# A change to a kernel

A Trainium2 kernel in raw Bass. Each change is traced through the code before it is run; then its result is given, and at the end why.

## The inputs

From the reference program:

~~~python
D_MODEL = 1024
BATCH = 1
SEQ = 512
DEPTH = 2
GRID_W = 64
CTX_LEN = 256
ROPE_BASE = 10000.0
ALPHA = (2 * DEPTH) ** 0.25
BETA = (8 * DEPTH) ** -0.25
N_EVEN = (DEPTH + 1) // 2
N_ODD = DEPTH // 2
Q_BLOCK = 128
EPS = 1e-5
NEG = -1e30
H_MLA = 8
MLA_NOPE = 64
MLA_ROPE = 32
MLA_V = 64
MLA_Q_LORA = 384
MLA_KV_LORA = 256
H_RET = 4
RET_DK = 128
RET_DV = 128
RET_CHUNK = 128
AB_IN = MLA_Q_LORA + MLA_KV_LORA + MLA_ROPE + 2 * H_RET * RET_DK + 2 * H_RET * RET_DV
AB_MIX = H_MLA * MLA_V + H_RET * RET_DV
H_M = 8
M_DK = 64
M_DV = 128
M_CHUNK = 64
CONV_W = 3
M_IN = 2 * H_M * M_DK + 2 * H_M * M_DV + 4 * H_M
M_MIX = H_M * M_DV
D_FF = -(-8 * D_MODEL // (3 * 256)) * 256
kernel_name = 'hybrid_mla_retention_mlstm_dit'
_drawn_inputs = setup_inputs
def setup_inputs(seed: int = 0) -> dict:
    key = jax.random.key(seed)
    ks = jax.random.split(key, 24)
    f32 = jnp.float32
    D = D_MODEL
    def nrm(k, shape, s):
        return s * jax.random.normal(k, shape, f32)
    ret_base = jnp.log1p(-(2.0 ** (-5.0 - jnp.arange(H_RET, dtype=f32))))
    f_lin = jnp.linspace(3.0, 6.0, H_M, dtype=f32)
    zeros_h = jnp.zeros((H_M,), f32)
    gate_base = jnp.stack([zeros_h, f_lin, zeros_h, f_lin])
    return {
        'x': nrm(ks[0], (BATCH, SEQ, D), 1.0),
        'c': nrm(ks[1], (BATCH, D), 1.0),
        'ctx': nrm(ks[2], (BATCH, CTX_LEN, D), 1.0),
        'c_ctx': nrm(ks[3], (D,), 1.0),
        'mod_w': nrm(ks[4], (DEPTH, D, 6 * D), 0.5 * D ** -0.5),
        'mod_b': nrm(ks[5], (DEPTH, 6 * D), 0.02),
        'ln_g': 1.0 + nrm(ks[6], (DEPTH, 2, D), 0.02),
        'ln_b': nrm(ks[7], (DEPTH, 2, D), 0.02),
        'ffn_w_in': nrm(ks[8], (DEPTH, D, 2 * D_FF), D ** -0.5),
        'ffn_w_out': nrm(ks[9], (DEPTH, D_FF, D), BETA * D_FF ** -0.5),
        'ab_w_in': nrm(ks[10], (N_EVEN, D, AB_IN), D ** -0.5),
        'mla_q_norm': 1.0 + nrm(ks[11], (N_EVEN, MLA_Q_LORA), 0.02),
        'mla_w_uq': nrm(ks[12], (N_EVEN, MLA_Q_LORA, H_MLA * (MLA_NOPE + MLA_ROPE)), MLA_Q_LORA ** -0.5),
        'mla_kv_norm': 1.0 + nrm(ks[13], (N_EVEN, MLA_KV_LORA), 0.02),
        'mla_w_ukv': nrm(ks[14], (N_EVEN, MLA_KV_LORA, H_MLA * (MLA_NOPE + MLA_V)), MLA_KV_LORA ** -0.5),
        'ret_log_decay': ret_base * (1.0 + nrm(ks[15], (N_EVEN, 2, H_RET), 0.05)),
        'ab_w_out': nrm(ks[16], (N_EVEN, AB_MIX, D), BETA * AB_MIX ** -0.5),
        'm_w_in': nrm(ks[17], (N_ODD, D, M_IN), D ** -0.5),
        'm_conv_w': nrm(ks[18], (N_ODD, CONV_W, 2 * H_M * M_DK), CONV_W ** -0.5),
        'm_conv_b': nrm(ks[19], (N_ODD, 2 * H_M * M_DK), 0.02),
        'm_gate_b': gate_base[None] + nrm(ks[20], (N_ODD, 4, H_M), 0.1),
        'm_norm_g': 1.0 + nrm(ks[21], (N_ODD, M_MIX), 0.02),
        'm_w_out': nrm(ks[22], (N_ODD, M_MIX, D), BETA * M_MIX ** -0.5),
    }
def setup_inputs(seed=0):
    import zlib
    import numpy as np
    out = dict(_drawn_inputs(seed))
    spreads = {}
    factors = {'ctx': 3.534,
     'c_ctx': 2.898,
     'mod_b': 4.931,
     'mla_q_norm': 8.0,
     'mla_w_uq': 8.0,
     'mla_kv_norm': 8.0,
     'mla_w_ukv': 3.29,
     'ret_log_decay': 3.245,
     'm_conv_b': 8.0,
     'm_norm_g': 8.0}
    for name, (base, spread) in spreads.items():
        noise = np.random.default_rng([zlib.crc32(name.encode()), seed]).standard_normal(out[name].shape)
        drawn = base * np.exp(spread * noise) if base else spread * noise
        out[name] = __import__('jax').numpy.asarray(drawn.astype(out[name].dtype))
    for name, factor in factors.items():
        out[name] = (out[name] * factor).astype(out[name].dtype)
    return out
~~~

## The kernel

This version passes the check below. Parts that the changes do not touch are left out, as marked.

~~~python
from contextlib import ExitStack
import numpy as np
import concourse.bass as bass
from concourse import mybir
F32 = mybir.dt.float32
F32R = mybir.dt.float32r
ALU = mybir.AluOpType
ACT = mybir.ActivationFunctionType
AX = mybir.AxisListType
P = 128
D = 1024
KD = D // P
LAT, CTX = 512, 256
T = LAT + CTX
TT = T // P
LT = LAT // P
# ... lines 17 to 22 left out
DQ = NOPE + ROPE
# ... lines 24 to 27 left out
D_FF = -(-8 * D // (3 * 256)) * 256
# ... lines 29 to 31 left out
UNIT = 1024
# ... lines 33 to 42 left out
V_QN, V_KVN, V_CW, V_CB, V_NG = 80, 83, 85, 109, 117
# ... lines 44 to 47 left out
K_ID, K_ONE, K_RR, K_RM = 0, 128, 256, 384
# ... lines 49 to 87 left out
def build(nc, x, c, ctx, c_ctx, mod_w, mod_b, ln_g, ln_b, ffn_w_in, ffn_w_out, ab_w_in, mla_q_norm, mla_w_uq,
# ... lines 89 to 91 left out
    def sb(name, shape, dt=F32, at=None):
        return (at or es).enter_context(nc.sbuf_tensor(name, shape, dt))
    def under(*specs):
        st = ExitStack()
        r = [sb(name, shape, dt, at=st) for name, shape, dt in specs]
        st.close()
        return r if len(r) > 1 else r[0]
# ... lines 99 to 101 left out
    ident, ones = kc[:, K_ID:K_ID + P], kc[:, K_ONE:K_ONE + P]
    rot_ret, rot_mla = kc[:, K_RR:K_RR + P], kc[:, K_RM:K_RM + P]
    selx = under(("selx", [P, KD, T], F32R))
    xT = sb("xT", [P, KD, T])
    ring = sb("ring", [P, RING, UNIT])
    vcol = sb("vcol", [P, P])
# ... lines 108 to 110 left out
    mrow = sb("mrow", [2, D])
# ... lines 112 to 115 left out
    _, u0 = under(("u0_pad", [P, 4 * T], F32), ("u0", [P, 2, T], F32R))
    _, nx, whi1 = under(("nx_pad", [P, 2 * LAT], F32), ("nx", [P, 2, LAT], F32R), ("whi1", [P, 2, UNIT], F32R))
# ... lines 118 to 122 left out
    ph = phase()
    xin = sb("xin", [P, TT, D], at=ph)
# ... lines 125 to 128 left out
    hx = under(("hx", [P, 2, KD, T], F32R))
    hx_raw = under(("hx_raw", [P, 2, KD, T], F32))
# ... lines 131 to 133 left out
    kh, mtmp = under(("kh", [P, H_MLA, T], F32), ("mtmp", [P, LAT], F32))
# ... lines 135 to 140 left out
    wsp_in0 = under(("wsp_in0", [P, 2, 2, UNIT], F32R))
# ... lines 142 to 144 left out
    ph = phase()
# ... lines 146 to 161 left out
    ph = phase()
    _, wsp_out0 = under(("wsp_out0_pad", [P, 320], F32), ("wsp_out0", [P, 2, 2, UNIT], F32R))
    qh = sb("qh", [P, H_MLA, T], at=ph)
    att = sb("att", [P, TT, H_MLA * MLA_V], at=ph)
    pa, qrope = lnbuf[:, 0:2, :], lnbuf[:, 4:6, :]
    Q_ROPE, Q_NOPE, KV_NOPE, KV_V = 0, H_MLA * ROPE, 0, H_MLA * NOPE
    QG = P // ROPE
    paT = sb("paT", [P, 2, T], at=ph)
    NI = H_MLA * TT
    nmx = sb("nmx", [P, NI], at=ph)
    den = sb("den", [P, 2, NI], at=ph)
# ... lines 173 to 179 stand in the diff
    mk = sb("mk", [P, H_M // 2, T], at=m1)
    wgr, wgf, wg, selr = under(("wgr", [P, KD, 4 * H_M], F32), ("wgf", [P, KD, P], F32), ("wg", [P, 2, KD, P], F32R),
                               ("selr", [P, SEL_W], F32))
    mv = sb("mv", [P, TT, H_M, M_DV + 1], at=m1)
# ... lines 184 to 189 stand in the diff
    fcol = sb("fcol", [P, 2, LT, H_M], at=m1)
    negm = lnbuf[:, :, :].rearrange("p a t -> p (a t)")[:, 0:2 * LAT].rearrange("p (d t) -> p d t", d=2)
    ph = phase()
    wlo1 = sb("wlo1", [P, 2, UNIT], F32R, at=ph)
    gb = sb("gb", [P, 1], at=ph)
    qr = under(("qr", [P, 2, LAT], F32))
    cpad = sb("cpad", [P, 2, T + 4], at=ph)
    cacc = sb("cacc", [P, 2, T + 2], at=ph)
    li = sb("li", [P, 2, T], at=ph)
    lf = sb("lf", [P, 2, T], at=ph)
    gt = sb("gt", [P, 2, T], at=ph)
    gbc = sb("gbc", [P, 2, T], at=ph)
    wr = lf
    qx = sb("qx", [P, 2, LAT], F32R, at=ph)
    ph.close()
    ph = phase()
    _, wsp_out1 = under(("wsp_out1_pad", [P, 816], F32), ("wsp_out1", [P, 2, 2, UNIT], F32R))
    pe_ = sb("pe", [P, 2, 2, 2, LAT], at=ph)
    kw = sb("kw", [P, 2, 2, TT, P], at=ph)
    stt_ = sb("states", [P, 2, 2, LT, M_DV + 1], at=ph)
    hbt = sb("hbt", [P, 2, 2, 2, M_DV], at=ph)
    dab = sb("dab", [P, 2, 2, 2], at=ph)
    dcol = sb("dcol", [P, 2, 2, LT], at=ph)
    mst = sb("mst", [P, LT * H_M, 6], at=ph)
    mmv = sb("mmv", [P, LT * H_M, 2], at=ph)
    mrs = sb("mrs", [P, LT * H_M], at=ph)
    ph.close()
    m1.close()
    ph = phase()
    hhi = sb("hhi", [P, KD, T], F32R, at=ph)
    hlo_raw = under(("hlo_raw", [P, KD, T], F32))
    hlo = sb("hlo", [P, KD, T], F32R, at=ph)
    ZW = T + 4
    uhi, ulo = under(("uhi", [P, 8, T], F32R), ("ulo", [P, 8, T], F32R))
    zhi, zlo = sb("zhi", [P, KD, ZW], F32R, at=ph), sb("zlo", [P, KD, ZW], F32R, at=ph)
    wsplit = sb("wsplit", [P, RING, 2, UNIT], F32R, at=ph)
    sg = sb("sg", [P, 2, T], at=ph)
    hu = sb("hu", [P, 2, T], at=ph)
    late_c = sb("late_c", [P, 2, 2, 4], at=ph)
    ph.close()
# ... lines 230 to 233 left out
    ph = phase()
    orow = sb("orow", [P, LT, D], at=ph)
    ph.close()
    PS = [es.enter_context(nc.psum_tensor(f"ps{i}", [P, 1024], F32)) for i in range(4)]
    def half(i):
        return PS[i // 2][:, 512 * (i % 2):512 * (i % 2) + 512]
    N_IN0, N_OUT, N_FFN, N_IN1 = 22, KD, sum(2 * nj + KD for _, nj in THIRDS), 24
# ... lines 241 to 248 left out
    for stage, count in STAGES:
        NB[stage], UB[stage], SB[stage] = len(freed_by), u, v
        for _ in range(count):
# ... lines 252 to 259 left out
    for stage, _ in STAGES:
# ... lines 261 to 266 left out
    NT = (T, LAT)
    SEGS = (((0, LAT, 0), (LAT, T, 1)), ((0, LAT, 0),))
    ALL_SEGS = SEGS[0]
# ... lines 270 to 292 left out
    oT_mm, oT_hi, oT_ev, z_ev = sem("oT_mm"), sem("oT_hi"), sem("oT_ev"), sem("z_ev")
# ... lines 294 to 300 left out
    m_o, m_num, mvar, mrstd, mn_done = (sem(s) for s in ("m_o", "m_num", "mvar", "mrstd", "mn_done"))
# ... lines 302 to 310 left out
    NP = H_M // 2
# ... lines 312 to 318 left out
        return PS[2 + i % 2]
    M_SCALE, R_SCALE, A_SCALE = M_DK ** -0.5, RET_D ** -0.5, DQ ** -0.5
    N_ATT = H_MLA * TT
    MLA = [("q_rope", g) for g in range(H_MLA // QG)] + [(kind, i) for kind in ("q_nope", "k_nope") for i in range(H_MLA // 2)] \
        + [("values", i) for i in range(TT // 2)]
    M_MOD = 5
    def mla_pair(m):
        return PS[(0, 2, 1)[m % 3]]
    def op_pair(i):
        return PS[i % 4]
    def ln_pairs(i):
        return (PS[0], PS[1]) if i % 2 else (PS[2], PS[3])
# ... lines 331 to 336 stand in the diff
    @block.sync
    def _(sp):
        def unit(n, dst, src):
            sp.dma_start(dst, src).then_inc(landed[n % RING], 16)
        def slot_free(n):
            if n >= RING:
                direct, i = freed_by[n - RING]
                sp.wait_ge(unit_done if direct else lo_made, i + 1)
        def mod_units(l, g):
            for k in range(KD):
                n = NB[f"mod{l}{g}"] + k
                slot_free(n)
                unit(n, ring[:, n % RING, :], mod_w[l, k * P:(k + 1) * P, g * D:(g + 1) * D])
# ... lines 350 to 441 left out
    def _(pe):
# ... lines 443 to 446 left out
        pe.transpose(half(0)[:, 0:96], brow[0:96, :], ident[0:96, 0:96])
        pe.transpose(half(1)[:, 0:V_ROWS], vrow[0:V_ROWS, :], ident[0:V_ROWS, 0:V_ROWS]).then_inc(vec_T, 1)
# ... lines 449 to 465 left out
        def mod_columns(l, g, pair):
            pe.wait_ge(mod_row, MOD_AT[l, g])
            for b in range(KD):
                mm = pe.transpose(pair[:, 2 * b:2 * b + 2], mrow[0:2, b * P:(b + 1) * P], ident[0:2, 0:2])
# ... lines 470 to 473 left out
        for k in range(KD):
# ... lines 475 to 477 left out
            for t in range(TT):
                mm = pe.transpose(PS[b][:, t * P:(t + 1) * P], xin[:, t, k * P:(k + 1) * P], ident)
# ... lines 480 to 496 left out
        def project(dst, w_hi, w_lo, h_hi, h_lo, first, last, segs):
            for w, h, st, sp_ in ((w_hi, h_hi, first, False), (w_hi, h_lo, False, False), (w_lo, h_hi, False, last)):
                for a, b, _ in segs:
                    mm = pe.matmul(dst[:, a:b], w, h[:, a:b], start=st, stop=sp_)
            return mm
        def rotate(r, bank, mat, src, lo, hi, done, evac):
            if r >= 2:
                pe.wait_ge(evac, r - 1)
            pe.matmul(bank[lo:hi, :], mat[lo:hi, lo:hi], src, start=True, stop=True).then_inc(done, 1)
        def rms_sums(first, count):
            for c in range(first, first + count):
                for a, b, _ in ALL_SEGS:
# ... lines 509 to 514 left out
        def feature_chunk(f, ks):
            hi = DQ if f == 5 else P
            split_unit("in0", f)
            for k in ks:
                if f < 2:
                    pe.wait_ge(input_lo, k + 1)
                w_hi, w_lo = (wsp_in0[:, a, f % 2, k * P:k * P + hi] for a in range(2))
                mm = project(PS[f % 3][0:hi, :], w_hi, w_lo, hx[:, 0, k, :], hx[:, 1, k, :], k == 0, k == KD - 1, ALL_SEGS)
# ... lines 523 to 551 left out
        def token_major(stage, i0, banks, wsp, h_hi, h_lo, ready):
            for q in range(4):
                i = i0 + q
                split_unit(stage, i)
                for k in (2 * q, 2 * q + 1):
                    w_hi, w_lo = (wsp[a][:, i % 2, 512 * (k % 2):512 * (k % 2) + 512] for a in range(2))
                    for t, b in banks:
# ... lines 559 to 561 left out
                        mm = three(half(b), ((h_hi[:, k, cols], w_hi), (h_lo[:, k, cols], w_lo)), k == 0, k == KD - 1)
                mm.then_inc(unit_done, 1)
        in0_parts = ((wsp_in0[:, 0], wsp_in0[:, 1]), hx[:, 0], hx[:, 1])
# ... lines 565 to 573 left out
        def ret_scores(h):
            pe.wait_ge(rope_done, 6 + h)
            for i, (j, seg) in enumerate(RET_TILES):
# ... lines 577 to 581 left out
                a, b, _ = ALL_SEGS[seg]
# ... lines 583 to 615 left out
        for m, (kind, i) in enumerate(MLA):
# ... lines 617 to 631 left out
            else:
                nk, k0 = (KKV, KQ) if kind == "k_nope" else (KQ, 0)
                for k in range(nk):
                    w, c0 = {"q_rope": (wuq, Q_ROPE), "q_nope": (wuq, Q_NOPE), "k_nope": (wukv, KV_NOPE)}[kind]
                    w = w[:, k, c0 + i * P:c0 + (i + 1) * P]
                    for a, b, _ in ALL_SEGS:
# ... lines 638 to 651 left out
        def att_scores(it):
# ... lines 653 to 660 left out
            for a, b, _ in (ALL_SEGS if t < LT else ALL_SEGS[1:]):
                mm = pe.matmul(PS[it % 2][:, a:b], qh[0:DQ, h, t * P:(t + 1) * P], kh[0:DQ, h, a:b], start=True, stop=True)
            mm.then_inc(att_s, 1)
        def att_transpose(it):
# ... lines 665 to 669 left out
            for j in range(0 if t < LT else LT, TT):
                mm = pe.transpose(PS[2][:, j * P:(j + 1) * P], pa[:, it % 2, j * P:(j + 1) * P], ident)
# ... lines 672 to 685 left out
        for i in range(N_ATT + 2):
            if i < N_ATT:
                att_scores(i)
            if i >= 2:
                att_values(i - 2)
            if 1 <= i <= N_ATT:
                att_transpose(i - 1)
            q, k = divmod(i - ATT_MOD_FIRST, ATT_MOD_STEP)
            if 0 <= q < len(ATT_MODS):
                if k == 0:
                    pe.wait_ge(mod_ev, MOD_AT[ATT_MODS[q - 1] if q else (0, 2)])
                if k < KD:
# ... lines 698 to 719 stand in the diff
                for k in range(KD):
# ... lines 721 to 727 stand in the diff
            mod_rows(*first, PS[2], 0, 3)
            ln_sums(i)
            mod_rows(*first, PS[2], 3, KD)
            if second:
                pe.wait_ge(z_ev, z)
                mod_rows(*second, PS[3], 0, 3)
            mod_columns(*first, PS[2])
            if second:
                mod_rows(*second, PS[3], 3, KD)
                mod_columns(*second, PS[3])
            pe.wait_ge(mod_ev, MOD_AT[second or first])
        def ln_sums(i):
            l = i // 2
            for q, (src, ready, count) in enumerate(((s1, ln_sum1, i + 1), (s2, ln_sum2, KD * (i + 1)))):
                pe.wait_ge(ready, count)
                for a, b, _ in SEGS[l]:
                    mm = pe.matmul(ln_pairs(i)[q][:, a:b], ones, src[:, a:b], start=True, stop=True)
                mm.then_inc(ln_mm, 1)
        def ffn(l):
            U, J = FB[l], JB[l]
            z0 = ZB[l] + KD
            for third, (j0, nj) in enumerate(THIRDS):
                def tile(s, k, hi, lo, last):
                    return project(PS[s], w_part(s, 0)[:, k * P:(k + 1) * P], w_part(s, 1)[:, k * P:(k + 1) * P], hi, lo, k == 0, last, SEGS[l])
# ... lines 752 to 800 left out
                with pe.Fori(0, 2) as it:
                    for s in range(4):
                        if s < 2:
                            pe.wait_ge(h_done, J + nj - 1 + s + H_CREDIT)
                        pe.wait_ge(z_ev, it * 4 + (z0 + KD * third + s - 3))
                        pe.wait_ge(lo_made, it * 4 + (U + s + 1))
                        for k in range(nj):
                            if s == 0:
                                pe.wait_ge(ulo_done, J + k + 1)
                            mm = tile(s, k, *hidden(third, k), k == nj - 1)
                        mm.then_inc(ffn_tile, 1)
                U += KD
# ... lines 813 to 819 stand in the diff
            w_hi, w_lo = (w[:, f % 2, k * P:(k + 1) * P] for w in (whi1, wlo1))
            return project(PS[f % 3], w_hi, w_lo, hT1[:, k, :], hlo1[:, k, :], k == 0, k == KD - 1,
                           ALL_SEGS if f >= 4 else ALL_SEGS[:1])
        pe.wait_ge(gate_w, 6)
        for k in range(KD + 2 * LAG):
            if k < KD:
                pe.wait_ge(input_lo, 2 * KD + k + 1)
                mm = project(PS[3], wg[:, 0, k, :], wg[:, 1, k, :], hT1[:, k, :], hlo1[:, k, :], k == 0, k == KD - 1, ALL_SEGS)
                if k == KD - 1:
                    mm.then_inc(gate_mm, 1)
            for f, kf in ((0, k - LAG), (1, k - 2 * LAG)):
                if 0 <= kf < KD:
# ... lines 832 to 843 left out
        in1_parts = ((whi1, wlo1), hT1, hlo1)
# ... lines 845 to 847 left out
        for d in range(2):
            for t in range(LT):
                at = (d * LT + t) * H_M
                pe.transpose(half(7)[:, at:at + H_M], li[0:H_M, d, t * P:(t + 1) * P], ident[0:H_M, 0:H_M])
        pe.wait_ge(floor_ok, 1)
        for d in range(2):
            for t in range(LT):
                at = (2 * LT + d * LT + t) * H_M
                pe.transpose(half(7)[:, at:at + H_M], gbc[0:H_M, d, t * P:(t + 1) * P], ident[0:H_M, 0:H_M])
        pe.wait_ge(wr_exp, 1)
        for d in range(2):
            for t in range(TT):
                at = (4 * LT + d * TT + t) * H_M
                mm = pe.transpose(half(7)[:, at:at + H_M], wr[0:H_M, d, t * P:(t + 1) * P], ident[0:H_M, 0:H_M])
# ... lines 862 to 865 left out
        for k in range(KD):
            split_unit("in1", 16 + k)
            for b in (4, 5, 6, 7, 0, 1, 2, 3):
# ... lines 869 to 871 left out
                mm = three(half(b), ((hT1[:, k, cols], whi1[:, k % 2, c0:c0 + 512]), (hlo1[:, k, cols], wlo1[:, k % 2, c0:c0 + 512])),
                           k == 0, k == KD - 1)
            mm.then_inc(unit_done, 1)
        def key_rows(p):
# ... lines 876 to 880 left out
            for t in range(TT):
                mm = pe.transpose(PS[1][:, t * P:(t + 1) * P], mk[:, p, t * P:(t + 1) * P], ident)
# ... lines 883 to 951 left out
        for p in range(1, NP + 1):
            i = LT * (p - 1)
            if p < NP:
                key_rows(p)
                max_rows(p, 0)
            m_values(i)
            if p < NP:
                query_rows(p)
                max_rows(p, 1)
            m_values(i + 1)
            if p < NP:
                m_scores(p)
            m_values(i + 2)
# ... lines 965 to 971 stand in the diff
        for k in range(KD):
            pe.wait_ge(x_new, k + 1)
            for t in range(LT):
                mm = pe.transpose(PS[t][:, k * P:(k + 1) * P], xT[:, k, t * P:(t + 1) * P], ident)
                if k == KD - 1:
                    mm.then_inc(out_mm, 1)
    @block.scalar
    def _(act):
        steps = 0
        def step(ins):
            nonlocal steps
# ... lines 983 to 985 left out
        rows = [(c[0], V_C, 8), (c_ctx, V_CC, 8), (ln_g.rearrange("l s n -> (l s n)"), V_LG, 32),
                (ln_b.rearrange("l s n -> (l s n)"), V_LB, 32), (mla_q_norm[0], V_QN, KQ), (mla_kv_norm[0], V_KVN, KKV),
                (m_conv_w[0].rearrange("w n -> (w n)"), V_CW, 24), (m_conv_b[0], V_CB, 8), (m_norm_g[0], V_NG, 8)]
        act.dma_start(kc[:, :], consts[:, 0:K_BASE]).then_inc(consts_in, 16)
        for src, at, nr in rows:
# ... lines 991 to 997 left out
        act.activation(scol[:, :], vcol[:, V_C:V_C + 16], ACT.Silu).then_inc(scol_ok, 1)
        def split_high(stage, i, w_hi, width=UNIT):
# ... lines 1000 to 1003 left out
            act.activation(w_hi[:, i % 2, :], ring[:, n % RING, :], ACT.Copy).then_inc(hi_made, 1)
        def next_input(i, hi, raw, scale, bias, ready, first, split=None):
            segs = ALL_SEGS if i < 3 else SEGS[1]
            split_after = {0: (0, 1), 2: (6, 7)}.get(i)
            for k in range(KD):
                act.wait_ge(ready, first + k + 1)
                for a, b, v in segs:
                    ins = act.activation(raw[:, k, a:b], xT[:, k, a:b], ACT.Identity, bias=bias(k, v), scale=scale(k, v))
                ins.then_inc(input_full, 1)
                act.wait_ge(input_full, KD * i + k + 1)
                act.activation(hi[:, k, 0:b], raw[:, k, 0:b], ACT.Copy).then_inc(input_hi, 1)
# ... lines 1015 to 1019 left out
        next_input(0, hx[:, 0], hx_raw[:, 1], lambda k, v: modc[:, 0, 1, k, v:v + 1], lambda k, v: modc[:, 0, 0, k, v:v + 1],
                   xT_ev, 0,
                   lambda i: split_high("in0", i, wsp_in0[:, 0]))
        def strips(h):
            b, lgf, lgb = h % 2, h, H_RET + h
            act.wait_ge(strip_in, 2 * h + 1)
            act.activation(strip[:, b, 0:REL_W], strip[:, b, 0:REL_W], ACT.Exp, scale=lgc[:, 0, lgf:lgf + 1])
            act.activation(strip[:, b, REL_W:], rel[:, 0:S2_W], ACT.Exp, scale=lgc[:, 0, lgf:lgf + 1], bias=lgc[:, 2, lgf:lgf + 1])
            act.activation(stripb, stripb, ACT.Exp, scale=lgc[:, 1, lgb:lgb + 1]).then_inc(strip_exp, 1)
            act.wait_ge(strip_in, 2 * h + 2)
            act.activation(stripb[:, 0:S2_W], rel[:, 0:S2_W], ACT.Exp, scale=lgc[:, 1, lgb:lgb + 1],
                           bias=lgc[:, 3, lgb:lgb + 1]).then_inc(strip_exp, 1)
        def inverse_rms(i, k):
            act.wait_ge(rms_mm, i + 1)
            act.activation(rms[:, i, :], PS[3][:, 0:T], ACT.Ln, scale=1.0 / (k * P), bias=epsc[:, :]).then_inc(rms_ln, 1)
            act.wait_ge(rms_ln, i + 1)
            act.activation(rms[:, i, :], rms[:, i, :], ACT.Exp, scale=-0.5).then_inc(rms_ready, 1)
        act.wait_ge(eps_ok, 1)
        for f in range(NF):
# ... lines 1039 to 1049 left out
            act.activation(dst, src, ACT.Copy).then_inc(ip_ev, 1)
# ... lines 1051 to 1059 left out
        for i in range(3):
            act.activation(rv[:, 2 * i:2 * i + 2, :], PS[i][:, :].rearrange("p (t d) -> p t d", t=2), ACT.Copy).then_inc(ip_ev, 1)
# ... lines 1062 to 1066 left out
        def ret_copy(h):
            act.wait_ge(ret_o, h + 1)
            for seg, (a, b) in enumerate(((0, LT), (LT, TT))):
                ins = act.activation(rv[:, a:b, h * RET_D:(h + 1) * RET_D],
                                     half(4 + 2 * (h % 2) + seg)[:, 0:(b - a) * P].rearrange("p (t d) -> p t d", d=P), ACT.Copy)
# ... lines 1072 to 1078 left out
        for m, (kind, i) in enumerate(MLA):
            if m == 3:
                act.wait_ge(ret_var, 1)
                step(act.activation(rrs[:, :], rmv[:, :, 1], ACT.Ln, bias=epsc[:, :]))
                act.activation(rrs[:, :], rrs[:, :], ACT.Exp, scale=-0.5).then_inc(ret_rstd, 1)
            act.wait_ge(mp_mm, m + 1)
            pair = mla_pair(m)
            if kind == "q_rope":
                ins = act.activation(qrope[:, i, :], pair[:, 0:T], ACT.Copy, scale=A_SCALE)
            elif kind == "values":
                ins = act.activation(va[:, 2 * i:2 * i + 2, :], pair[:, :].rearrange("p (t d) -> p t d", t=2), ACT.Copy)
            else:
                dst, scale = (qh, A_SCALE) if kind == "q_nope" else (kh, 1.0)
                for j in range(2):
                    ins = act.activation(dst[0:NOPE, 2 * i + j, :], pair[NOPE * j:NOPE * (j + 1), 0:T], ACT.Copy, scale=scale)
# ... lines 1094 to 1101 left out
        def att_copy(it):
# ... lines 1103 to 1105 left out
            act.activation(paT[:, it % 2, 0:LAT], PS[2][:, 0:LAT], ACT.Copy).then_inc(att_tA, 1)
# ... lines 1107 to 1111 left out
        def ln_square(i, m):
# ... lines 1113 to 1117 left out
            act.activation(sq[:, m % 2, 0:NT[l]], xT[:, m, 0:NT[l]], ACT.Square).then_inc(ln_sq, 1)
        def layer_norm(i):
            l, nt = i // 2, NT[i // 2]
# ... lines 1121 to 1123 left out
            act.activation(lnm[:, 0:nt], sums, ACT.Copy, scale=1.0 / D)
            act.activation(s1[:, 0:nt], sums, ACT.Square, scale=1.0 / D).then_inc(ln_mean, 1)
            act.wait_ge(ln_var, i + 1)
            step(act.activation(lnr[:, 0:nt], s2[:, 0:nt], ACT.Ln))
            act.activation(lnr[:, 0:nt], lnr[:, 0:nt], ACT.Exp, scale=-0.5).then_inc(ln_rstd, 1)
        def from_norm(i, hi, raw, split):
            act.wait_ge(gains_ok, i + 1)
            next_input(i + 1, hi, raw, lambda k, v: gain[:, i, 0, k, v:v + 1], lambda k, v: gain[:, i, 1, k, v:v + 1],
                       ln_norm, KD * i, split)
        def late_high(l, m):
            act.wait_ge(z_ev, ZB[l] + m + 1)
            for a, b, v in SEGS[l]:
                ins = act.activation(zhi[:, m, a:b], xT[:, m, a:b], ACT.Copy, scale=gain[:, 2 * l, 0, m, v:v + 1])
            ins.then_inc(z_hi, 1)
        def ffn_split(l, u, s, width, n_of):
            act.wait_ge(landed[(NB[f"ffn{l}"] + s) % RING], n_of)
            if not isinstance(u, int) or u - 3 + TILE_CREDIT > 0:
                act.wait_ge(ffn_tile, u + (TILE_CREDIT - 3))
# ... lines 1142 to 1157 stand in the diff
                    split_high(f"out{l}", m + 2, w_hi)
                else:
                    ffn_split_static(l, m + 2 - KD, UNIT)
                if m == 0:
                    act.wait_ge(gains_ok, 2 * l + 1)
                late_high(l, m)
                ln_square(2 * l, m)
            act.wait_ge(unit_done, UB[f"out{l}"] + KD)
            ffn_split_static(l, 2, UNIT)
            ffn_split_static(l, 3, UNIT)
            layer_norm(2 * l)
        def ffn(l):
            nt, first = NT[l], NB[f"ffn{l}"]
# ... lines 1171 to 1174 left out
            def late_silu(j):
                act.wait_ge(late_gate, 2 * l + j + 1)
                for a, b, v in SEGS[l]:
                    ins = act.activation(sg[:, j, a:b], sg[:, j, a:b], ACT.Silu, bias=late_c[:, j, 1, 2 * v + 1:2 * v + 2])
                ins.then_inc(silu_done, 1)
            def late_u(j):
                act.wait_ge(h_done, JB[l] + j + 1 + H_CREDIT)
                act.activation(hidden(0, j)[0][:, 0:nt], hu[:, j, 0:nt], ACT.Copy).then_inc(uhi_done, 1)
# ... lines 1183 to 1193 left out
            for third, (j0, nj) in enumerate(THIRDS):
# ... lines 1195 to 1198 left out
                def high(it, jj):
# ... lines 1200 to 1202 left out
                    act.activation(dst, hu[:, jj, 0:nt], ACT.Copy).then_inc(uhi_done, 1)
# ... lines 1204 to 1213 left out
                        v = V + 4 * last + 2 * jj + q + 2
                        split_static(v, UNIT if jj == 0 else nj * P)
                    silu(last, jj)
                    high(last, jj)
                V += 2 * nj
                for m in range(KD):
                    if m + 2 < KD:
                        split_static(V + m + 2, nj * P)
                    elif third < 2:
                        split_static(V + m + 2, UNIT)
                    if third == 2:
                        ln_square(2 * l + 1, m)
# ... lines 1226 to 1232 stand in the diff
        for g in range(4):
            act.dma_start(gb[32 * g:32 * g + H_M, :], m_gate_b[0, g].unsqueeze(1)).then_inc(gate_in, 16)
        act.dma_start(selr[0:NROW, :], consts[0:NROW, K_SEL:K_SEL + SEL_W]).then_inc(gate_in, 16)
        from_norm(1, hT1, hlo1_raw, lambda i: split_high("in1", i, whi1))
        act.wait_ge(gate_in, 16 * 6)
        split_high("in1", 2, whi1)
        act.wait_ge(gate_mm, 1)
        for g, dst in enumerate((li, gt, li, gt)):
            act.activation(dst[0:H_M, g // 2, :], PS[3][32 * g:32 * g + H_M, 0:T], ACT.Identity,
                           bias=gb[32 * g:32 * g + H_M, :]).then_inc(gate_ev, 1)
        def conv_in(f):
            if f >= 2:
# ... lines 1245 to 1250 left out
            ins = act.activation(cpad[:, f % 2, 1:1 + LAT], PS[f % 3][:, 0:LAT], ACT.Copy)
            if f >= 4:
                ins = act.activation(cpad[:, f % 2, LAT + 3:T + 3], PS[f % 3][:, LAT:T], ACT.Copy)
            ins.then_inc(f_ev, 1)
        def conv_out(f):
            act.wait_ge(conv_done, f + 1)
            bias = vcol[:, V_CB + f:V_CB + f + 1]
# ... lines 1258 to 1274 left out
        act.activation(gbc[0:H_M, :, 0:LAT], gbc[0:H_M, :, 0:LAT], ACT.Exp, scale=-1.0).then_inc(floor_ok, 1)
# ... lines 1276 to 1282 left out
        act.activation(qx[0:H_M, :, :], qr[0:H_M, :, :], ACT.Copy).then_inc(qx_hi, 1)
        act.wait_ge(rows_ok, 1)
        act.activation(nx[0:H_M, :, :], negm[0:H_M, :, :], ACT.Copy).then_inc(nx_hi, 1)
        act.activation(selx[0:NROW, 0:SEL_W // (T - LAT), LAT:T], selr[0:NROW, :].rearrange("p (k n) -> p k n", n=T - LAT),
                       ACT.Copy).then_inc(sel_ok, 1)
        pairs = ((0, 1, 2), (3, 0, 1))
        for g in range(2):
            for i in range(10 + 4 * g, 14 + 4 * g):
                split_high("in1", i, whi1)
            for i, b in enumerate(pairs[g]):
                for q in range(2):
                    ins = act.activation(mv[:, 2 * i + q, 4 * g:4 * g + 4, 0:M_DV],
                                         half(2 * b + q).rearrange("p (h d) -> p h d", h=4), ACT.Copy)
# ... lines 1296 to 1299 left out
        for t in (2, 3, 0, 1):
            act.activation(mo[:, t, :], PS[t][:, :], ACT.Sigmoid).then_inc(vg_ev, 1)
        act.wait_ge(tr_ev, 3)
        def m_inverse_std(i):
# ... lines 1304 to 1306 left out
            act.activation(mrs[:, cols], mrs[:, cols], ACT.Exp, scale=-0.5).then_inc(mrstd, 1)
# ... lines 1308 to 1313 left out
                for c in range(LT):
                    cols = slice(c * P, (c + 1) * P)
                    ins = act.activation(pe_[:, p % 2, b, d, cols], half(d)[:, cols], ACT.Exp, bias=acol[:, d, c, h:h + 1])
                ins.then_inc(mexp, 1)
        m_exps(0, 0)
        m_exps(0, 1)
        for p in range(1, NP + 1):
            i = LT * (p - 1)
            if p < NP:
                m_exps(p, 0)
            if p >= 2:
                m_inverse_std(p - 2)
# ... lines 1326 to 1332 stand in the diff
            g, b = V_LG + KD * 3 + k, V_LB + KD * 3 + k
            act.activation(xT[:, k, 0:LAT], xT[:, k, 0:LAT], ACT.Identity, bias=vcol[:, b:b + 1],
                           scale=vcol[:, g:g + 1]).then_inc(x_new, 1)
        for t in (0, 2):
            act.wait_ge(out_mm, t + 1)
            act.activation(orow[:, t, :], PS[t][:, :], ACT.Copy).then_inc(out_ev[t % 2], 1)
    @block.vector
    def _(dve):
        steps = 0
        def step(ins):
            nonlocal steps
            steps += 1
# ... lines 1345 to 1351 left out
        dve.tensor_copy(vcol[:, 0:V_ROWS], half(1)[:, 0:V_ROWS]).then_inc(vec_ev, 1)
# ... lines 1353 to 1381 left out
        def low_chunk(i, k, hi, lo, raw):
            n = T if i < 3 else LAT
            dve.wait_ge(input_hi, KD * i + k + 1)
            dve.tensor_tensor(lo[:, k, 0:n], raw[:, k, 0:n], hi[:, k, 0:n].bitcast(F32), ALU.subtract).then_inc(input_lo, 1)
        for k in range(KD):
            low_chunk(0, k, hx[:, 0], hx[:, 1], hx_raw[:, 1])
        def gains(i):
            l, g0 = ((0, 3), (1, 0), (1, 3))[i]
            for v in range(2):
                sc, sh = modc[:, l, g0 + 1, :, v], modc[:, l, g0, :, v]
                dve.tensor_tensor(gain[:, i, 0, :, v], sc, vcol[:, V_LG + KD * i:V_LG + KD * (i + 1)], ALU.mult)
                step(dve.tensor_tensor(gain[:, i, 1, :, v], sc, vcol[:, V_LB + KD * i:V_LB + KD * (i + 1)], ALU.mult))
                ins = dve.tensor_tensor(gain[:, i, 1, :, v], gain[:, i, 1, :, v], sh, ALU.add)
            ins.then_inc(gains_ok, 1)
        dve.tensor_scalar(again[:, :], vcol[:, V_LG:V_LG + 64], ALPHA, None, ALU.mult)
# ... lines 1397 to 1400 left out
        for c in range(KQ + KKV):
            i = 0 if c < KQ else 1
            dve.wait_ge(rms_ready, i + 1)
            dve.scalar_tensor_tensor(cqkv[:, c, :], cqkv[:, c, :], vcol[:, V_QN + c:V_QN + c + 1], rms[:, i, :],
                                     ALU.mult, ALU.mult).then_inc(cq_norm, 1)
        def rope(r, bank, X, tab, tmp, lo, hi, mm, ev, done):
            dve.wait_ge(mm, r + 1)
            dve.tensor_tensor(tmp[lo:hi, :], bank[lo:hi, :], tab[lo:hi, 1, :], ALU.mult).then_inc(ev, 1)
            step(dve.tensor_tensor(X, X, tab[lo:hi, 0, :], ALU.mult))
            dve.tensor_tensor(X, X, tmp[lo:hi, :], ALU.add).then_inc(done, 1)
# ... lines 1411 to 1439 left out
        def ret_weigh(h):
            if h >= 2:
                dve.wait_ge(ret_o, h - 1)
            for i, (j, seg) in enumerate(RET_TILES):
                s = 8 * h + i
                dve.wait_ge(ret_s, s + 1)
                a, b, _ = ALL_SEGS[seg]
# ... lines 1447 to 1524 left out
        def z_update(l, g, m, pair):
            for a, b, v in SEGS[l]:
# ... lines 1527 to 1529 left out
        def ln_sum(i, m, z):
            nt = NT[i // 2]
# ... lines 1532 to 1540 left out
        def layer_norm(i, parts=None, mod=None, mod2=None, between=None):
            nt = NT[i // 2]
            dve.wait_ge(ln_mm, 2 * i + 2)
            dve.wait_ge(ln_mean, i + 1)
            step(dve.scalar_tensor_tensor(s2[:, 0:nt], ln_pairs(i)[1][:, 0:nt], 1.0 / D, s1[:, 0:nt], ALU.mult, ALU.subtract))
# ... lines 1546 to 1574 left out
        def late_low(l, m):
            dve.wait_ge(z_hi, KD * l + m + 1)
            for a, b, v in SEGS[l]:
# ... lines 1578 to 1580 left out
        def late_tile(l, j, g, dst):
            nt, nc_ = NT[l], 2 * (2 - l)
# ... lines 1583 to 1589 left out
            dve.wait_ge(ffn_tile, FT[l] + 2 * j + 2 + TILE_CREDIT)
            late_tile(l, j, 1, sg[:, j, :]).then_inc(late_gate, 1)
        def late_values(l, j):
            dve.wait_ge(uhi_done, JB[l] + j - 1 + U_CREDIT)
            step(late_tile(l, j, 0, hu[:, j, :]))
        def late_product(l, j):
            dve.wait_ge(silu_done, JB[l] + j + 1)
            for a, b, v in SEGS[l]:
                ins = dve.scalar_tensor_tensor(hu[:, j, a:b], hu[:, j, a:b], late_c[:, j, 0, 2 * v + 1:2 * v + 2], sg[:, j, a:b],
                                               ALU.add, ALU.mult)
            ins.then_inc(h_done, 1)
        def late_rest(l, j):
# ... lines 1602 to 1616 stand in the diff
                g_at, b_at = NT[l] + 2 * v, NT[l] + 2 * v + 1
                g_, b_ = gain[:, 2 * l, 0, :, v], gain[:, 2 * l, 1, :, v]
                step(dve.tensor_scalar(zhi[:, :, g_at], g_, -1.0, None, ALU.mult))
                step(dve.tensor_copy(zhi[:, :, b_at], b_))
                dve.scalar_tensor_tensor(zlo[:, :, g_at], g_, -1.0, zhi[:, :, g_at].bitcast(F32), ALU.mult, ALU.subtract)
                ins = dve.tensor_tensor(zlo[:, :, b_at], b_, zhi[:, :, b_at].bitcast(F32), ALU.subtract)
            ins.then_inc(z_cols, 1)
            for m in range(KD):
                dve.wait_ge(unit_done, UB[f"out{l}"] + m + 1)
                dve.wait_ge(xa_done, KD * 2 * l + m + 1)
                z_update(l, 2, m, op_pair(m))
                if m >= 1:
                    late_low(l, m - 1)
                    ln_sum(2 * l, m - 1, ZB[l] + m)
            late_low(l, KD - 1)
            ln_sum(2 * l, KD - 1, ZB[l] + KD)
            parts = {3: late_gates, 4: late_values, 5: late_product, 7: late_rest}
            layer_norm(2 * l, (hhi, hlo, hlo_raw), between=lambda k: parts[k](l, 0) if k in parts else None)
            for part in (late_gates, late_values, late_product, late_rest):
                part(l, 1)
        def ffn(l):
            nt = NT[l]
            V, J, z0 = 0, JB[l], ZB[l] + KD
            for third, (j0, nj) in enumerate(THIRDS):
                with dve.Fori(0 if third else 1, nj // 2) as it:
                    for jj in range(2):
# ... lines 1643 to 1647 left out
                        hi = uhi[:, bass.ds(j, 1), 0:nt].rearrange("p a t -> p (a t)")
                        lo = ulo[:, bass.ds(j, 1), 0:nt].rearrange("p a t -> p (a t)")
                        dve.tensor_tensor(lo, hu[:, jj, 0:nt], hi.bitcast(F32), ALU.subtract).then_inc(ulo_done, 1)
# ... lines 1651 to 1653 left out
                    if third == 0:
                        dve.wait_ge(xa_done, KD * (2 * l + 1) + m + 1)
                    else:
                        dve.wait_ge(z_ev, z0 + KD * (third - 1) + m + 1)
                    z_update(l, 5, m, PS[m % 4])
                    if third == 2 and m >= 1:
                        ln_sum(2 * l + 1, m - 1, z0 + 2 * KD + m)
                V += KD
                J += nj
            ln_sum(2 * l + 1, KD - 1, z0 + 3 * KD)
            if l == 0:
# ... lines 1665 to 1671 stand in the diff
        dve.scalar_tensor_tensor(g_, z_, -1.0, z_, ALU.mult, ALU.min).then_inc(ls_in, 1)
        def conv(f):
            w = LAT if f < 4 else T + 2
            dve.wait_ge(f_ev, f + 1)
            if f >= 2:
                dve.wait_ge(silu_ev, f - 1)
            y = cacc[:, f % 2, 0:w]
            def tap(i):
                return vcol[:, V_CW + 8 * i + f:V_CW + 8 * i + f + 1]
            step(dve.tensor_scalar(y, cpad[:, f % 2, 1:1 + w], tap(1), None, ALU.mult))
            step(dve.scalar_tensor_tensor(y, cpad[:, f % 2, 0:w], tap(0), y, ALU.mult, ALU.add))
# ... lines 1683 to 1770 left out
        def m_denominators(i):
# ... lines 1772 to 1783 left out
            for b in range(2):
                at = 512 * b + M_DV + 1
                cols_ = slice((2 * p + b) * M_DV, (2 * p + b + 1) * M_DV)
                ins = dve.scalar_tensor_tensor(hb[:, c, cols_], out_bank(i)[:, at:at + M_DV], dd[:, b, 1:2], hbt[:, i % 2, b, 0, :],
                                               ALU.mult, ALU.add)
            ins.then_inc(m_num, 1)
        def m_stats(i):
            p, c = divmod(i, LT)
            dve.wait_ge(m_num, i + 1)
            for h in (2 * p, 2 * p + 1):
                ins = dve.bn_stats(mst[:, h * LT + c, :], hb[:, c, h * M_DV:(h + 1) * M_DV])
# ... lines 1795 to 1803 left out
        for p in range(1, NP + 1):
            i = LT * (p - 1)
            if p < NP:
# ... lines 1807 to 1811 left out
            if p < NP:
# ... lines 1813 to 1815 left out
            if p < NP:
# ... lines 1817 to 1819 left out
            if p < NP:
                m_states(p)
            m_denominators(i + 3)
            m_stats(i + 2)
        step(m_stats(LT * NP - 1))
        m_aggregate(NP - 1)
        dve.wait_ge(mrstd, NP)
        for h in (H_M - 2, H_M - 1):
            for t in range(LT):
                j = h * LT + t
                dst = hb[:, t, h * M_DV:(h + 1) * M_DV]
                ins = dve.tensor_scalar(dst, dst, mmv[:, j, 0:1], mrs[:, j:j + 1], ALU.subtract, ALU.mult)
        step(ins)
        cols = slice((H_M - 2) * M_DV, H_M * M_DV)
# ... lines 1834 to 1840 stand in the diff
            dve.tensor_copy(orow[:, t, :], PS[t][:, :]).then_inc(out_ev[t % 2], 1)
    @block.gpsimd
    def _(pool):
        def scale_chunk(k):
            pool.wait_ge(input_full, k + 1)
            pool.tensor_scalar(xT[:, k, 0:T], xT[:, k, 0:T], ALPHA, None, ALU.mult).then_inc(xa_done, 1)
        def residual_chunk(i, k):
            nt = NT[(i + 1) // 2]
            pool.wait_ge(input_full, KD * (i + 1) + k + 1)
            pool.tensor_scalar(xT[:, k, 0:nt], xT[:, k, 0:nt], again[:, KD * i + k:KD * i + k + 1],
                               again[:, 32 + KD * i + k:32 + KD * i + k + 1], ALU.mult, ALU.add).then_inc(xa_done, 1)
        def layer_norm(i):
            nt = NT[i // 2]
# ... lines 1854 to 1856 left out
        def split_low(stage, i, w_hi, w_lo):
            n = NB[stage] + i
            pool.wait_ge(hi_made, SB[stage] + i + 1)
            pool.tensor_tensor(w_lo[:, i % 2, :], ring[:, n % RING, :], w_hi[:, i % 2, :].bitcast(F32),
# ... lines 1861 to 1865 left out
        def out_projection(l, wsp):
            split_low(f"out{l}", 0, wsp[:, 0], wsp[:, 1])
            split_low(f"out{l}", 1, wsp[:, 0], wsp[:, 1])
            for m in range(KD):
                if m + 2 < KD:
                    split_low(f"out{l}", m + 2, wsp[:, 0], wsp[:, 1])
                else:
                    ffn_low(l, FB[l] + m + 2 - KD + 1, m + 2 - KD, UNIT)
                ln_sum(2 * l, m)
            for v in (2, 3):
                ffn_low(l, FB[l] + v + 1, v, UNIT)
            layer_norm(2 * l)
        def ln_sum(i, m):
            nt = NT[i // 2]
# ... lines 1880 to 1885 left out
        def ffn(l):
            def low(u, s, width):
                ffn_low(l, u, s, width)
            full = sum(2 * nj + KD for _, nj in THIRDS[:2]) + 2 * THIRDS[2][1]
# ... lines 1890 to 1915 left out
        out_projection(0, wsp_out0)
# ... lines 1917 to 1951 left out
        def m_normalise(p):
            pool.wait_ge(mrstd, p + 1)
            for h in (2 * p, 2 * p + 1):
                for t in range(LT):
                    j = h * LT + t
                    dst = hb[:, t, h * M_DV:(h + 1) * M_DV]
# ... lines 1958 to 1961 left out
            pool.tensor_tensor(mo[:, :, cols], mo[:, :, cols], hb[:, :, cols], ALU.mult).then_inc(mn_done, 1)
        m_select(0, 0)
        m_select(0, 1)
        for p in range(1, NP + 1):
            i = LT * (p - 1)
            if p < NP:
                m_select(p, 0)
            if p < NP:
# ... lines 1970 to 1972 left out
        out_projection(1, wsp_out1)
# ... lines 1974 to 1978 left out
def kernel(**inputs):
# ... lines 1980 to 1990 left out
    args.append(nc.dram_tensor("out", (1, LAT, D), F32, kind="ExternalOutput").ap())
# ... lines 1992 to 1994 left out
~~~

## The check

Each version is built for the chip and then run in the instruction-level simulator with its race detector on. The run must end, and the outputs must be finite and agree with the reference within bounds. A version can fail by a data race, a semaphore race, a deadlock, NaN or inf, wrong values, a read of memory that it has not written, or a refusal by the build. The simulator fills memory that was never written with NaN and refuses most reads of bytes that still belong to an earlier tile. The race detector takes semaphore waits and drains, with what follows from them, as order. Queue order serves between TensorE's matmuls and transposes, except in the row-tile case below; on another engine it does not order a compute instruction's write after an earlier compute instruction's read, whatever the distance. It also counts as data races, when nothing orders them, two engines on one PSUM bank and 32-partition quadrant, reads included; two matmuls from different row tiles of one tiling mode into one bank and quadrant; and two Pool instructions in which different Q7 cores both read or both write the same 16 partitions, the cores being counted from each operand's start partition. A wait on an engine's compute instruction covers its earlier compute instructions. Most reads of SBUF or PSUM bytes last written under another tensor's name are refused, padding included.

## Change 1, to the kernel above

~~~diff
--- before.py
+++ after.py
@@ -173,7 +173,7 @@
     ph.close()
     m0.close()
     m1 = phase()
-    hb = under(("hb", [P, LT, D], F32))
+    oT_a, hb = under(("oT_a", [P, KD // 2, LAT], F32R), ("hb", [P, LT, D], F32))
     hT1 = sb("hT1", [P, KD, T], F32R, at=m1)
     hlo_out1 = under(("hlo_out1", [P, KD, LAT], F32R))
     mq = sb("mq", [P, H_M // 2, LAT], at=m1)
@@ -184,6 +184,7 @@
     hlo1 = under(("hlo1", [P, KD, T], F32R))
     hlo1_raw = under(("hlo1_raw", [P, KD, T], F32))
     mo = sb("mo", [P, LT, H_M * M_DV], at=m1)
+    oT_b = under(("oT_b", [P, KD // 2, LAT], F32R))
     qs = sb("qs", [P, 2, 2, LAT], at=m1)
     acol = sb("acol", [P, 2, LT, H_M], at=m1)
     wcol = sb("wcol", [P, 2, TT, H_M], at=m1)
@@ -331,6 +332,10 @@
     def lat_items(it):
         return (it // TT) * LT + min(it % TT + 1, LT)
     LAG = 2
+    def out_hi(l, c):
+        return hx[:, 0, c, :] if l == 0 else (oT_a, oT_b)[c // 4][:, c % 4, :]
+    def oT_bank(l, c):
+        return op_pair(c) if l == 0 else half(c)
     NORM_ENDS = (2, 4, 6, 8)
     SUB_DVE, LEAD = KD - 2, 3
     block = es.enter_context(nc.Block())
@@ -698,22 +703,26 @@
                     mod_rows_stacked(*ATT_MODS[q], half(7), k, k + 1)
                 if k == ATT_MOD_STEP - 1:
                     mod_columns(*ATT_MODS[q], half(7))
-        def out_projection(l, source, h_hi, h_lo, wsp):
-            for c in range(KD):
-                if c >= 4:
+        def turn_chunk(l, c, source):
+            for t in range(NT[l] // P):
+                mm = pe.transpose(oT_bank(l, c)[:, t * P:(t + 1) * P], source(c, t), ident)
+            mm.then_inc(oT_mm, 1)
+        def m_source(c, t):
+            return mo[:, t, c * P:(c + 1) * P]
+        def out_projection(l, source, h_lo, wsp):
+            for c in range(0 if l == 0 else 4, KD):
+                if l == 0 and c >= 4:
                     pe.wait_ge(oT_ev, KD * l + c - 3)
-                if l == 1 and c < 2:
-                    pe.wait_ge(mn_done, NP - 1 + c)
-                if l == 1 and c == 2:
+                if l == 1 and c == 4:
                     pe.wait_ge(m_num, LT * NP)
+                if l == 1 and c % 2 == 0:
+                    pe.wait_ge(mn_done, c // 2 + 1)
                 if l == 0 and c == 3:
                     pe.wait_ge(mod_ev, MOD_AT[ATT_MODS[-1]])
-                for t in range(NT[l] // P):
-                    mm = pe.transpose(op_pair(c)[:, t * P:(t + 1) * P], source(c, t), ident)
-                mm.then_inc(oT_mm, 1)
+                turn_chunk(l, c, source)
             for m in range(KD):
                 if m < 4:
-                    pe.wait_ge(oT_ev, KD * l + 5 + m)
+                    pe.wait_ge(oT_ev, KD * l + (5 + m if l == 0 else 2 * m + 1))
                 else:
                     pe.wait_ge(z_ev, ZB[l] + m - 3)
                 split_unit(f"out{l}", m)
@@ -721,7 +730,7 @@
                     if m == 0:
                         pe.wait_ge(oT_ev, KD * l + k + 1)
                     w_hi, w_lo = (wsp[:, a, m % 2, k * P:(k + 1) * P] for a in range(2))
-                    mm = project(op_pair(m), w_hi, w_lo, h_hi[:, k, :], h_lo[:, k, :], k == 0, k == KD - 1, SEGS[l])
+                    mm = project(op_pair(m), w_hi, w_lo, out_hi(l, k), h_lo[:, k, :], k == 0, k == KD - 1, SEGS[l])
                 mm.then_inc(unit_done, 1)
         def ln_with_mod(i, z, first, second=None):
             pe.wait_ge(z_ev, z - 1)
@@ -813,7 +822,7 @@
                 J += nj
         pe.wait_ge(att_n, N_ATT)
         out_projection(0, lambda c, t: att[:, t, c * P:(c + 1) * P] if c < 4 else rg[:, t, (c - 4) * P:(c - 3) * P],
-                       hx[:, 0], hx[:, 1], wsp_out0)
+                       hx[:, 1], wsp_out0)
         ffn(0)
         ln_with_mod(1, ZB[1], (1, 2), (1, 3))
         def m_chunk(f, k):
@@ -965,7 +974,12 @@
             if p < NP:
                 m_updates(p)
             m_values(i + 3)
-        out_projection(1, lambda c, t: mo[:, t, c * P:(c + 1) * P], hT1, hlo_out1, wsp_out1)
+            if p == NP:
+                for c in range(4):
+                    if c % 2 == 0:
+                        pe.wait_ge(mn_done, c // 2 + 1)
+                    turn_chunk(1, c, m_source)
+        out_projection(1, m_source, hlo_out1, wsp_out1)
         ffn(1)
         ln_sums(3)
         pe.wait_ge(ln_rstd, 4)
@@ -1142,16 +1156,16 @@
             act.activation(w_part(s, 0)[:, 0:width], ring[:, (NB[f"ffn{l}"] + s) % RING, 0:width], ACT.Copy).then_inc(hi_made, 1)
         def ffn_split_static(l, v, width):
             ffn_split(l, FT[l] + v, v % 4, width, 16 * ((NB[f"ffn{l}"] + v) // RING + 1))
-        def out_projection(l, hT, w_hi):
+        def out_projection(l, w_hi):
             nt = NT[l]
             split_high(f"out{l}", 0, w_hi)
             split_high(f"out{l}", 1, w_hi)
             for c in range(KD):
                 act.wait_ge(oT_mm, KD * l + c + 1)
                 if l == 0:
-                    ins = act.activation(hT[:, c, 0:nt], op_pair(c)[:, 0:nt], ACT.Copy)
+                    ins = act.activation(out_hi(l, c)[:, 0:nt], op_pair(c)[:, 0:nt], ACT.Copy)
                 else:
-                    ins = act.activation(hT[:, c, 0:nt], op_pair(c)[:, 0:nt], ACT.Copy, scale=vcol[:, V_NG + c:V_NG + c + 1])
+                    ins = act.activation(out_hi(l, c)[:, 0:nt], oT_bank(l, c)[:, 0:nt], ACT.Copy, scale=vcol[:, V_NG + c:V_NG + c + 1])
                 ins.then_inc(oT_hi, 1)
             for m in range(KD):
                 if m + 2 < KD:
@@ -1226,7 +1240,7 @@
                 V += KD
                 J += nj
             layer_norm(2 * l + 1)
-        out_projection(0, hx[:, 0], wsp_out0[:, 0])
+        out_projection(0, wsp_out0[:, 0])
         ffn(0)
         act.wait_ge(lo_made, SB["in1"])
         act.dma_start(wgr[:, :, :], m_w_in[0].rearrange("(k p) n -> p k n", p=P)[:, :, C_MG:C_MG + 4 * H_M]).then_inc(gate_in, 16)
@@ -1326,7 +1340,7 @@
             if p < NP:
                 m_exps(p, 1)
         m_inverse_std(NP - 1)
-        out_projection(1, hT1, wsp_out1[:, 0])
+        out_projection(1, wsp_out1[:, 0])
         ffn(1)
         for k in range(KD):
             act.wait_ge(ln_norm, KD * 3 + k + 1)
@@ -1602,15 +1616,15 @@
             nt, (hi, lo) = NT[l], hidden(0, j)
             dve.wait_ge(uhi_done, JB[l] + j + 1 + U_CREDIT)
             dve.tensor_tensor(lo[:, 0:nt], hu[:, j, 0:nt], hi[:, 0:nt].bitcast(F32), ALU.subtract).then_inc(ulo_done, 1)
-        def out_projection(l, in_hi, in_lo):
+        def out_projection(l, in_lo):
             nt = NT[l]
             for c in range(KD):
                 dve.wait_ge(oT_hi, KD * l + c + 1)
-                hi = in_hi[:, c, 0:nt].bitcast(F32)
+                hi = out_hi(l, c)[:, 0:nt].bitcast(F32)
                 if l == 0:
                     ins = dve.tensor_tensor(in_lo[:, c, 0:nt], op_pair(c)[:, 0:nt], hi, ALU.subtract)
                 else:
-                    ins = dve.scalar_tensor_tensor(in_lo[:, c, 0:nt], op_pair(c)[:, 0:nt], vcol[:, V_NG + c:V_NG + c + 1], hi,
+                    ins = dve.scalar_tensor_tensor(in_lo[:, c, 0:nt], oT_bank(l, c)[:, 0:nt], vcol[:, V_NG + c:V_NG + c + 1], hi,
                                                    ALU.mult, ALU.subtract)
                 ins.then_inc(oT_ev, 1)
             for v in range(2 - l):
@@ -1665,7 +1679,7 @@
                 layer_norm(1, (hT1, hlo1, hlo1_raw), (1, 2), (1, 3))
             else:
                 layer_norm(3)
-        out_projection(0, hx[:, 0], hx[:, 1])
+        out_projection(0, hx[:, 1])
         ffn(0)
         dve.wait_ge(gate_ev, 4)
         z_, g_, b_ = gt[0:H_M, :, :], gbc[0:H_M, :, :], lf[0:H_M, :, :]
@@ -1834,7 +1848,7 @@
         dve.wait_ge(mn_done, NP - 1)
         dve.tensor_tensor(mo[:, :, cols], mo[:, :, cols], hb[:, :, cols], ALU.mult).then_inc(mn_done, 1)
         gains(2)
-        out_projection(1, hT1, hlo_out1)
+        out_projection(1, hlo_out1)
         ffn(1)
         for t in (1, 3):
             dve.wait_ge(out_mm, t + 1)
~~~

### Trace

1. Hunks in order.
- `hb` becomes `oT_a, hb = under(...)`: `oT_a` is 4·512·4 = 8192 B per partition, and `hb` (16384 B) moves up by 8192 B.
- `oT_b` (8192 B) is placed under the tensors that follow `mo`.
- `out_hi` and `oT_bank` are new helpers. Layer 1 transposes now go to `half(c)`, one 2 KiB bank each, instead of `op_pair(c)`.
- PE: `turn_chunk` and `m_source` are added. `out_projection` loses `h_hi` and starts at c=4 for layer 1. The waits on `oT_ev`, `m_num` and `mn_done` change, and the project operand is `out_hi(l, k)`.
- PE main body: the layer 0 call changes. At p == NP, chunks 0..3 are turned after `m_values(i + 3)`.
- ACT and DVE: they write and read `out_hi` and `oT_bank`. The calls lose the high argument.

2. PSUM for the transposes. Layer 1 has NT = 512, so four 128-column transposes fill half(c) exactly. Chunks 0..3 take PS[0] and PS[1]; chunks 4..7 take PS[2] and PS[3], the pairs returned by `return PS[2 + i % 2]` for the values. Are the values still being read? Before c=4 stands `pe.wait_ge(m_num, LT * NP)`, that is 16, one per (p, c), so the last denominators have read PS[2] and PS[3]. For chunks 0..3 the earlier readers of PS[0] and PS[1] (among them `m_exps` on half(d), and the key and update rows) must be covered by earlier waits on PE, such as those inside `m_values`. Those lines are left out, so nothing is concluded there.

3. Project banks against chunk evacuation. Project m writes `op_pair(m)[:, 0:512]`, which is half(2m). The wait is `2 * m + 1`: m=0 needs 1 (chunk 0), m=1 needs 3 (chunk 2, half 2), m=2 needs 5 (half 4), m=3 needs 7 (half 6). From m=4 on, `z_ev` of m-3 covers the earlier use of the bank. In m=0 the loop over k also waits up to `KD * l + 8`. The counts agree.

4. `mn_done`. Head pair p normalises `mo` columns for chunks 2p and 2p+1. The waits are c=0→1, c=2→2, c=4→3, c=6→4. Pool gives the earlier increments in p order, and DVE gives the fourth after `dve.wait_ge(mn_done, NP - 1)`. Value 4 therefore has only one source, and 1..3 come from Pool alone. Can PE block on itself? The early waits stand after the final `m_values(i + 3)`, so PE withholds nothing that Pool's pairs 0 and 1 need. No cycle appears.

5. Placement of `oT_a`. With offset 0 at the start of `m1`: `oT_a` 0..8192, `hb` 8192..24576, and `hT1` (8·768·4 = 24576) 0..24576. ACT can write `oT_a` while `hb` is still in use for heads 6 and 7, but the two are disjoint. `hT1`'s last readers are the in1 projections, earlier on PE's queue than the `oT_mm` that ACT waits for. `hhi` later covers 0..24576 but belongs to the norm after this projection. This place closes.

6. Placement of `oT_b`. The live allocations in `m1` are: `hT1` 24576; `mq` 4·512·4 = 8192 → 32768; `mk` 4·768·4 = 12288 → 45056; `mv` 6·8·129·4 = 24768 → 69824; `mo` 16384 → 86208. So `oT_b` is 86208..94400, exactly over `qs` (8192 B). Is `qs` dead? ACT writes `oT_b` only after `oT_mm` of chunk 4, behind every `m_values` on PE, so use by PE is over. That end of its lifetime closes.

7. Who takes those bytes next? After `m1.close()` the FFN phase starts at the same offset: `hhi` 0..24576, `hlo` ..49152, `zhi` 8·772·4 = 24704 → 73856, `zlo` 73856..98560, then `wsplit`. Cross-check: `qs` to `fcol` ends at 94400 + 256 + 384 + 256 = 95296, and `wsp_out1_pad` of 816·4 = 3264 B puts `wsp_out1` at 98560, precisely the end of `zlo`. The base is therefore the same, and the old layout kept the projection's weight buffer clear of `zhi` and `zlo`. `oT_b` at 86208..94400 lies wholly inside `zlo`.

8. Is `zlo` written while `oT_b` is live? Chunk k of `zlo` starts at 73856 + 3088k: k=4 at 86208, k=5 at 89296, k=6 at 92384. DVE's `out_projection(1, ...)` writes `zlo[:, :, g_at]` and `zlo[:, :, b_at]` right after the evacuation loop, with g_at = 512 and b_at = 513. For k=4 these bytes are 86208 + 2048 = 88256..88264, columns 0 and 1 of `oT_b[:, 1]` (chunk 5). For k=5 they are 91344..91352, columns 260 and 261 of `oT_b[:, 2]` (chunk 6). For k=6 they start at 94432, beyond `oT_b`.

9. Is there an order? Before these writes DVE has only `dve.wait_ge(oT_hi, KD * l + c + 1)`, which ACT raises; the printed lines up to `z_cols` contain no wait on PE's projections. PE reads `out_hi(1, 5)` and `out_hi(1, 6)` in every m from 0 to 7, and m=0 may begin k=5 once `oT_ev` reaches KD + 6. The Trainium skill's overview says that engines run in parallel unless a semaphore stands between them, and that unsynchronised access to one memory is a hazard. PE's reads in m=0 and DVE's column writes have no path from read to write: `unit_done` of m=0 is waited for only afterwards, at the top of DVE's m loop.

10. A second overlap follows. At m=5 DVE runs `late_low(1, 4)`, after `unit_done` of m=5; by the layout it fills `zlo` chunk 4, 86208..88256, which is all of `oT_b[:, 0]`. PE still reads that for m=6 and 7. At m=6 and 7 the next chunks follow. The store's body is partly left out, but the column writes suffice.

11. Would it also be a foreign read or wrong values? PE at m=4 waits `z_ev` for update 0, which follows the column writes in DVE's program, so by then it reads `zlo` bytes under the name `oT_b`. That is certain as well, but later. Around m=0 the pace is similar on both sides: one DVE evacuation of 512 PSUM columns per chunk against three 512-column matmuls. PE's k=5 read therefore probably starts before the `zlo` columns are stored, since two further evacuations and two `zhi` operations stand between. The store then meets an unordered earlier read.

12. Operands elsewhere. `out_hi` is F32R for both layers, matching the low part and the weights; ACT and DVE may read PSUM and write SBUF; in layer 1 the slices `[:, 0:nt]` have 512 columns. Layer 0 keeps `hx[:, 0]`, its banks and its waits. These places close.

13. Weighing. The new buffer `oT_b` outlives `qs`, under which it was put, into the time when `zlo` is written. The unordered pair of PE read and DVE write exists on every schedule and is met first. The refused foreign read and the damaged operands come behind it. The forecast is a data race in SBUF between layer 1's output projection and the `zlo` column stores.

Verdict before the run: it fails with a data race (chance of passing: 4 in 100).

### Result

The version read memory that it had not written, or went out of bounds.

~~~text
RuntimeError: Attempt to read data for sbuf tensor oT_b (id: 73) accessed memory that's potentially conflicting with
  - zlo (line 93, 
~~~

## Trying a fix

Steps 7 to 11 found it: the refused read is `oT_b` (id 73), and `zlo`, whose line 93 entry is cut, took its bytes. The repair needs 8192 bytes untouched until the last projection; 40960..49152, behind `hlo_out1`, belongs only to `hlo` later.

~~~diff
--- before.py
+++ after.py
@@ -176,5 +176,5 @@
     oT_a, hb = under(("oT_a", [P, KD // 2, LAT], F32R), ("hb", [P, LT, D], F32))
     hT1 = sb("hT1", [P, KD, T], F32R, at=m1)
-    hlo_out1 = under(("hlo_out1", [P, KD, LAT], F32R))
+    hlo_out1, oT_b = under(("hlo_out1", [P, KD, LAT], F32R), ("oT_b", [P, KD // 2, LAT], F32R))
     mq = sb("mq", [P, H_M // 2, LAT], at=m1)
     mk = sb("mk", [P, H_M // 2, T], at=m1)
@@ -185,5 +185,4 @@
     hlo1_raw = under(("hlo1_raw", [P, KD, T], F32))
     mo = sb("mo", [P, LT, H_M * M_DV], at=m1)
-    oT_b = under(("oT_b", [P, KD // 2, LAT], F32R))
     qs = sb("qs", [P, 2, 2, LAT], at=m1)
     acol = sb("acol", [P, 2, LT, H_M], at=m1)
~~~

`oT_b` now ends at 49152, where `zhi` begins, and `hlo` is written only in the norm after all eight projections. The new risk is the tail of `mk` and the first 4096 bytes of `mv`; their printed readers are on PE, ahead of the chunk 4 transposes that ACT awaits. Left-out readers of `mk` or `mv`, and of PS[0] and PS[1] before the early turns, remain possible but unlikely. A pass is expected. Chance of passing: 86 in 100.

The patched version passed the check.

The patch cures the fault on the check's run, with no wait added and nothing given up; it was not run on a chip. "belongs only to `hlo` later" is false, as `hlo_raw` is placed on the same bytes. "their printed readers are on PE" holds for `mk` alone: `mv` has no printed reader, so that part was a guess at left-out lines. That `hlo` is written only in the norm is read from the printed call `layer_norm(2 * l, (hhi, hlo, hlo_raw), ...)`, as most of the norm's body is left out.

## Why change 1 failed

The deciding rule is the check's: most reads of bytes last written under another tensor's name are refused. PE's read of `oT_b` after the `zlo` column stores breaks it.

Before the change the high parts lay in `hT1`, which ends at 24576 and shares its bytes only with `hhi` in the FFN phase. The `zlo` column stores could not reach them.

A chip's output would be harmed (not run): matmuls would take `zlo` values as operands.

The trace in hindsight. Steps 6 to 10 found the overlap behind the failure, and their byte counts hold on recount. Steps 11 and 13 went wrong in the ranking. Step 11 called the foreign read "certain as well, but later" and relied on PE's k=5 read "probably" starting before the column stores. That pace was estimated from operation counts, and nothing printed fixes it. Step 13 turned it into "is met first".

PE rereads chunks 5 and 6 at each m, but if the m=0 read precedes the stores, the race of step 9 is met at the store first. The race of step 9 is real by the code, but the message does not report it.

The patched version has neither fault: its high parts end where `zhi` begins, and `zlo` lies beyond that.

To carry over. When a buffer is placed over bytes that the next phase reuses, compare its last read with that phase's first write to those bytes. If a read of those bytes can come after the write, with no write under the buffer's own name between, most such reads are refused, and this should be weighed against the race.
